# A change to a kernel

A Trainium2 kernel in Tile. Each change is traced through the code before it is run; then its result is given, and at the end why.

## The inputs

From the reference program:

~~~python
D_MODEL = 1024
BATCH = 1
SEQ = 512
DEPTH = 2
N_MIXERS = 2
EPS = 1e-6
HYENA_ORDER = 2
HYENA_EMB_DIM = 33
HYENA_BANDS = (HYENA_EMB_DIM - 1) // 2
HYENA_FILTER_HIDDEN = 64
HYENA_SHORT_CONV = 3
HYENA_FAST_DECAY_PCT = 0.3
HYENA_SLOW_DECAY_PCT = 1.5
HYENA_DECAY_TARGET = 1e-2
HYENA_N_DIRS = 2
MLA_HEADS = 8
QK_NOPE = 128
QK_ROPE = 64
V_HEAD = 128
Q_LORA = 256
KV_LORA = 128
ROPE_THETA = 10000.0
Q_BLOCK = 128
SOFTMAX_SCALE = 1.0 / math.sqrt(QK_NOPE + QK_ROPE)
N_EXPERTS = 16
EXPERT_FF = 1024
EC_CAPACITY_FACTOR = 2
kernel_name = 'hybrid_hyena_mla_ecmoe_encoder'
~~~

The reference program's inputs, by name, type and shape:

~~~text
x: float32 [1, 512, 1024]
c: float32 [1, 1024]
positions: int32 [1, 512]
ada_w: float32 [2, 1024, 6144]
ada_b: float32 [2, 6144]
norm_mix_g: float32 [2, 1024]
norm_ffn_g: float32 [2, 1024]
hy_w_in: float32 [1, 1024, 3072]
hy_b_in: float32 [1, 3072]
hy_conv_w: float32 [1, 3, 3072]
hy_conv_b: float32 [1, 3072]
hy_f_w1: float32 [1, 33, 64]
hy_f_b1: float32 [1, 64]
hy_f_w2: float32 [1, 64, 64]
hy_f_b2: float32 [1, 64]
hy_f_w3: float32 [1, 64, 2048]
hy_f_freq: float32 [1, 64]
hy_f_bias: float32 [1, 1, 1024]
hy_w_out: float32 [1, 1024, 1024]
hy_b_out: float32 [1, 1024]
mla_w_in: float32 [1, 1024, 448]
mla_q_norm_g: float32 [1, 256]
mla_w_qb: float32 [1, 256, 1536]
mla_kv_norm_g: float32 [1, 128]
mla_w_kvb: float32 [1, 128, 2048]
mla_w_out: float32 [1, 1024, 1024]
moe_w_router: float32 [2, 1024, 16]
moe_w_gate: float32 [2, 16, 1024, 1024]
moe_w_up: float32 [2, 16, 1024, 1024]
moe_w_down: float32 [2, 16, 1024, 1024]
final_norm_g: float32 [1024]
~~~

## The kernel

This version passes the check below. Parts that the changes do not touch are left out, as marked.

~~~python
import math
from contextlib import ExitStack
import concourse.bass as bass
import concourse.tile as tile
# ... lines 5 to 10 stand in the diff
AF = mybir.ActivationFunctionType
OP = mybir.AluOpType
AX = mybir.AxisListType
P = 128
D = 1024
T = 512
NC = T // P
KD = D // P
HL = 512
EPS = 1e-6
NE = 16
CAP = 64
FF = 1024
HEADS = 8
SM_SCALE = 1.0 / math.sqrt(192.0)
TWO_PI = 2.0 * math.pi
MAGIC = 12582912.0
PI_A = 6.28125
PI_B = 0.0019340515136718750
PI_C = TWO_PI - PI_A - PI_B
def build(tc, ins, out, dbg=None):
    nc = tc.nc
    ctx = ExitStack()
    with ctx:
        _build(ctx, tc, nc, ins, out, dbg)
# ... lines 36 to 50 stand in the diff
        return psp.tile([P, HL], FT, name=name, tag="bk")
    def tap(name, ap):
        if dbg and name in dbg:
            nc.sync.dma_start(dbg[name], ap)
    def dram(name):
# ... lines 56 to 61 stand in the diff
    wf = sm.tile([P, 2, 64], FT, name="wf")
    V.memset(wf, 0.0)
    load(wf[0:33, 0, :], dram("hy_f_w1")[0])
    load(wf[0:64, 1, :], dram("hy_f_w2")[0])
    fb = sm.tile([64, 3], FT, name="fb")
    with nc.allow_non_contiguous_dma(reason="small columns"):
        for i, n in enumerate(("hy_f_b1", "hy_f_b2", "hy_f_freq")):
            load(fb[:, i:i + 1], dram(n)[0].rearrange("(p o) -> p o", o=1))
    v2 = t2("v2", [P, P])
    load(v2[0:8], dram("c")[0].rearrange("(a p) -> a p", p=P))
    load(v2[8:24], dram("norm_mix_g").rearrange("l (a p) -> (l a) p", p=P))
    load(v2[24:40], dram("norm_ffn_g").rearrange("l (a p) -> (l a) p", p=P))
    load(v2[40:42], dram("mla_q_norm_g")[0].rearrange("(a p) -> a p", p=P))
    load(v2[42:43], dram("mla_kv_norm_g")[0].rearrange("(a p) -> a p", p=P))
    v3 = t2("v3", [P, P])
    load(v3[4:100], dram("ada_b").rearrange("l (a p) -> (l a) p", p=P))
    pos_i = sm.tile([4, P], I32, name="pos_i")
    load(pos_i, dram("positions")[0].rearrange("(a p) -> a p", p=P))
    V.tensor_copy(v3[0:4], pos_i)
    v1 = t2("v1", [P, P])
    load(v1[0:24], dram("hy_b_in")[0].rearrange("(a p) -> a p", p=P))
    load(v1[24:96], dram("hy_conv_w")[0].rearrange("w (a p) -> (w a) p", p=P))
    load(v1[96:120], dram("hy_conv_b")[0].rearrange("(a p) -> a p", p=P))
    fbias = t4([P, D], "fbias")
    load(fbias[0:1], dram("hy_f_bias")[0])
    tq = sm.tile([P, 4], FT, name="tq")
    load(tq, dram("k_tq"))
    dl = t4([P, D], "dl")
    load(dl, dram("k_delta").rearrange("(o n) -> o n", o=1).to_broadcast([P, D]))
    w3s = slot([P, 2048], "w3s")
    V.memset(w3s, 0.0)
    load(w3s[0:64, :], dram("hy_f_w3")[0])
    dft = slot([P, 4, 4, P], "dft")
    load(dft, dram("k_dft").rearrange("s r q m -> q s r m"))
    Cm, Sm, IC, IS = (dft[:, i] for i in range(4))
    ada_q = []
    ada_acc = {}
    def ada_load(l, g, k):
        w_v = dram("ada_w")[l].rearrange("(k p) n -> p k n", p=P)
        w = slot([P, 2048], "ada_w")
        load(w, w_v[:, k, g * 2048:(g + 1) * 2048])
        ada_q.append((l, g, k, w))
    for k in range(4):
        ada_load(0, 0, k)
    x_sb = per.tile([P, NC, D], FT, name="x_sb")
# ... lines 107 to 116 left out
    ident = per.tile([P, P], FT, name="ident")
# ... lines 118 to 121 left out
    G.iota(iota1, pattern=[[1, CAP]], base=1, channel_multiplier=0, allow_small_or_imprecise_dtypes=True)
# ... lines 123 to 125 left out
    G.iota(tri, pattern=[[1, P]], base=0, channel_multiplier=-1, allow_small_or_imprecise_dtypes=True)
    V.tensor_scalar(tri, tri, 0.0, None, op0=OP.is_ge)
# ... lines 128 to 131 left out
    Sn = t2("Sn", [P, 4, P])
# ... lines 133 to 145 left out
    b_in = cols1[:, 0:24]
    cw = [cols1[:, 24 + 24 * i:48 + 24 * i] for i in range(3)]
    cb = cols1[:, 96:120]
    gmix = [cols2[:, 8 + 8 * l:16 + 8 * l] for l in range(2)]
    gffn = [cols2[:, 24 + 8 * l:32 + 8 * l] for l in range(2)]
# ... lines 151 to 153 left out
    mods = {}
    def ada_step():
# ... lines 156 to 159 left out
        for j in range(4):
            TE.matmul(acc[32 * j:32 * j + 32, :], csr[:, k, :], w[:, j * HL:(j + 1) * HL],
                      start=(k == 0), stop=(k == KD - 1))
        if k == KD - 1:
            row = t2("adarow")
            S.copy(row, acc)
            return lambda: ada_cols(l, g, row)
        return None
    def ada_cols(l, g, row):
        pt = bank("adat")
        for i in range(4):
            TE.transpose(pt[:, i * P:(i + 1) * P], row[:, i * P:(i + 1) * P], ident)
        col = per.tile([P, 4, 4], FT, name=f"mod{l}{g}")
        o = l * 48 + g * 16
        V.tensor_add(col, pt.rearrange("p (i j x) -> p j i x", i=4, x=32)[:, :, :, 0],
                     ab[:, o:o + 16].rearrange("p (j i) -> p j i", i=4))
        mods[l, g] = col.rearrange("p j i -> p (j i)")
    def bcast_cols(col8):
        dst = per.tile([P, D], FT, name="gbc", tag="gbc")
        for h in range(2):
            pb = bank("bc")
            for i in range(4):
                k = h * 4 + i
                dg = sm.tile([P, P], FT, name="dgp", tag="dgp", bufs=2)
                V.tensor_scalar(dg, ident, col8[:, k:k + 1], None, op0=OP.mult)
                TE.matmul(pb[:, i * P:(i + 1) * P], ones, dg, start=True, stop=True)
            S.copy(dst[:, h * HL:(h + 1) * HL], pb)
        return dst
    def scale_cols(col8, g, name):
        a = per.tile([P, KD], FT, name=name)
        V.scalar_tensor_tensor(a, col8, 1.0, g, op0=OP.add, op1=OP.mult)
        return a
    def rstd_of(src, n, width, name):
        ss = sm.tile([P, n], FT, name=name + "_ss")
        for c in range(n):
            scr = t2("scr").bitcast(BF16)
            S.activation(scr[:, 0:width], src(c), AF.Square, accum_out=ss[:, c:c + 1])
        r = sm.tile([P, n], FT, name=name + "_r")
        V.tensor_scalar(r, ss, 1.0 / width, EPS, op0=OP.mult, op1=OP.add)
        G.tensor_tensor(r, r, half[:, 0:n], op=OP.pow)
        return r
    def diags(r, n):
        dg = t2("dg", [P, 4, P])
        for c in range(n):
# ... lines 204 to 223 stand in the diff
        V.tensor_scalar(kf, kf, MAGIC, None, op0=OP.add)
        V.tensor_scalar(kf, kf, -MAGIC, None, op0=OP.add)
        V.scalar_tensor_tensor(dst, kf, -PI_A, a, op0=OP.mult, op1=OP.add)
        V.scalar_tensor_tensor(dst, kf, -PI_B, dst, op0=OP.mult, op1=OP.add)
        if shift:
            V.tensor_scalar(dst, dst, shift, None, op0=OP.add)
        V.scalar_tensor_tensor(dst, kf, -PI_C, dst, op0=OP.mult, op1=OP.add)
        V.tensor_scalar(dst, dst, math.pi, -math.pi, op0=OP.min, op1=OP.max)
    cur = zf
    for i in range(2):
        pb = bank("f")
        TE.matmul(pb[0:64, :], wf[:, i, :], cur, start=True, stop=True)
        ang = t2("fang")
        V.tensor_scalar(ang[0:64], pb[0:64, :], fb[:, i:i + 1], fb[:, 2:3], op0=OP.add, op1=OP.mult)
        red = t2("fred")
        reduce_angle(red[0:64], ang[0:64], 0.0, [64, HL])
        cur = t2("fh")
        V.memset(cur, 0.0)
        S.activation(cur[0:64], red[0:64], AF.Sin)
    S.activation(csr, cols2[:, 0:8, None].to_broadcast([P, KD, 32]), AF.Silu)
    hfb = [[slot([P, 4, HL], f"hfb{d}{h}") for h in range(2)] for d in range(2)]
    for r in range(4):
        dec = t4([P, D], "dec")
        S.activation(dec, dl, AF.Exp, scale=tq[:, r:r + 1])
        for h in range(2):
            sl = slice(h * HL, (h + 1) * HL)
            pair = []
            for d in range(2):
                pb = bank("f3")
                TE.matmul(pb, cur[:, r * P:(r + 1) * P], w3s[:, d * D + h * HL:d * D + (h + 1) * HL], start=True, stop=True)
                dst = t2("fd") if r % 2 == 0 else hfb[d][h][:, r, :]
                V.tensor_mul(dst, pb, dec[:, sl])
                pair.append(dst)
            if r == 0:
                V.tensor_add(pair[0][0:1], pair[0][0:1], fbias[0:1, sl])
                V.memset(pair[1][0:1], 0.0)
            if r % 2 == 0:
                G.tensor_tensor(hfb[0][h][:, r, :], pair[0], pair[1], op=OP.add)
                V.tensor_tensor(hfb[1][h][:, r, :], pair[0], pair[1], op=OP.subtract)
        ada_step()
        if r % 2:
# ... lines 265 to 325 stand in the diff
            if fins:
                fins.pop(0)()
            if ada_q:
                f = ada_step()
# ... lines 330 to 421 stand in the diff
        V.tensor_mul(tm, pb, g1bc[:, sl])
        V.tensor_add(x_sb[:, c, sl], x_sb[:, c, sl], tm)
    def load_wo(w_dram):
        w_v = w_dram.rearrange("(k p) n -> p k n", p=P)
        ws = []
        for a in range(4):
            w = slot([P, 2, D], "wo")
# ... lines 429 to 443 stand in the diff
        def __init__(self, l):
            self.items = [(l, n, e, a) for e in range(NE) for n in ("moe_w_gate", "moe_w_up", "moe_w_down") for a in range(4)]
            self.tiles = []
        def fetch(self, n):
            while len(self.tiles) < min(n, len(self.items)):
                l, name, e, a = self.items[len(self.tiles)]
                w = slot([P, 2, FF], "w")
                load(w, dram(name)[l, e].rearrange("(k p) n -> p k n", p=P)[:, 2 * a:2 * a + 2, :])
                self.tiles.append(w)
        def get(self, e, m):
            self.fetch((e * 3 + m + 1) * 4)
            ts = self.tiles[(e * 3 + m) * 4:(e * 3 + m) * 4 + 4]
            return lambda k: ts[k // 2][:, k % 2, :]
    def moe_prep(l, A2, B2):
        wra = t2("wra", [P, KD, 32])
        V.memset(wra, 0.0)
        TT(wra[:, :, 0:NE], wrs[:, l], A2[:, :, None].to_broadcast([P, KD, NE]), op=OP.mult)
        B2r = t4([P, KD, P], "B2r")
        V.tensor_copy(B2r, B2[:, :, None].to_broadcast([P, KD, P]))
        pbz = bank("rb")
        for k in range(KD):
            TE.matmul(pbz[:, 0:NE], B2r[:, k, :], wrs[:, l, k, :], start=(k == 0), stop=(k == KD - 1))
        rb = sm.tile([P, NE], FT, name="rbias")
        V.tensor_copy(rb, pbz[:, 0:NE])
        return wra, rb
    def x1T_chunk(xT, ss, c):
        for kh in range(2):
            pt = bank("x1t")
            for i in range(4):
                k = kh * 4 + i
                TE.transpose(pt[:, i * P:(i + 1) * P], x_sb[:, c, k * P:(k + 1) * P], ident)
            (V.tensor_copy if kh else S.copy)(xT[kh][:, :, c * P:(c + 1) * P], pt.rearrange("p (i q) -> p i q", i=4))
        scr = t2("scr").bitcast(BF16)
        S.activation(scr[:, 0:D], x_sb[:, c, :], AF.Square, accum_out=ss[:, c:c + 1])
    def rstd_fin(ss):
        r = sm.tile([P, NC], FT, name="xn_r")
# ... lines 480 to 486 stand in the diff
        for rr in range(2):
            for j in range(4):
                k = rr * 4 + j
                TE.matmul(pl[32 * j:32 * j + 32, :], wra[:, k, :], xT[k // 4][:, k % 4, :], start=(rr == 0), stop=(rr == 1))
        part = t2("lpart")
        V.tensor_copy(part, pl)
        pl2 = bank("lg2")
        for c in range(NC):
            TE.matmul(pl2[:, c * NE:(c + 1) * NE], part[:, c * P:(c + 1) * P], sel16, start=True, stop=True)
        lg = sm.tile([P, NC, NE], FT, name="lgt")
        for c in range(NC):
            V.scalar_tensor_tensor(lg[:, c, :], pl2[:, c * NE:(c + 1) * NE], r[:, c:c + 1], rb, op0=OP.mult, op1=OP.add)
        mx = sm.tile([P, NC], FT, name="lmx")
        V.tensor_reduce(out=mx, in_=lg, op=OP.max, axis=AX.X)
        TT(lg, lg, mx[:, :, None].to_broadcast([P, NC, NE]), op=OP.subtract)
        S.activation(lg, lg, AF.Exp)
        V.tensor_reduce(out=mx, in_=lg, op=OP.add, axis=AX.X)
        V.reciprocal(mx, mx)
        TT(lg, lg, mx[:, :, None].to_broadcast([P, NC, NE]), op=OP.mult)
        pa = bank("aff")
        for c in range(NC):
            TE.transpose(pa[0:NE, c * P:(c + 1) * P], lg[:, c, :], ident)
# ... lines 509 to 514 stand in the diff
            V.match_replace(out=aff[0:NE], in_to_replace=v8, in_values=aff[0:NE], imm_value=-1.0)
        V.tensor_scalar(aff[0:NE], aff[0:NE], 0.0, None, op0=OP.is_lt)
        pm = bank("pm")
        for c in range(NC):
            TE.transpose(pm[:, c * NE:(c + 1) * NE], aff[0:NE, c * P:(c + 1) * P], ident[0:NE, 0:NE])
        mT = sm.tile([P, NC, NE], FT, name="mT")
        mTf = mT.rearrange("p c e -> p (c e)")
        V.tensor_copy(mTf, pm[:, 0:NC * NE])
        pf = bank("pf")
        TE.matmul(pf[:, 0:NC * NE], tri, mTf, start=True, stop=False)
        for c in range(1, NC):
            TE.matmul(pf[:, c * NE:NC * NE], ones, mTf[:, 0:(NC - c) * NE], start=False, stop=(c == NC - 1))
        sv = sm.tile([P, NC, NE], FT, name="sv")
        V.tensor_mul(sv.rearrange("p c e -> p (c e)"), pf[:, 0:NC * NE], mTf)
        xn = [slot([P, 2, D], "xn2") for _ in range(2)]
        for c in range(NC):
            S.activation(xn[c // 2][:, c % 2, :], x_sb[:, c, :], AF.Copy, scale=r[:, c:c + 1])
        gb = []
        def gather(pr):
            ohT = t2("ohT", [P, NC, 2, CAP])
            TT(ohT, iota1[:, None, None, :].to_broadcast([P, NC, 2, CAP]),
               sv[:, :, 2 * pr:2 * pr + 2, None].to_broadcast([P, NC, 2, CAP]), op=OP.is_equal)
            xs = t4([P, KD, P], "xs")
            for kh in range(2):
                pg = bank("pg")
                for i in range(4):
                    k = kh * 4 + i
# ... lines 542 to 544 left out
                for i in range(4):
                    k = kh * 4 + i
                    if i % 2:
                        V.tensor_scalar(xs[:, k, :], pg[:, i * P:(i + 1) * P], A2[:, k:k + 1], B2[:, k:k + 1], op0=OP.mult, op1=OP.add)
                    else:
                        S.activation(xs[:, k, :], pg[:, i * P:(i + 1) * P], AF.Identity, bias=B2[:, k:k + 1], scale=A2[:, k:k + 1])
            return ohT, xs
        def scatter_hots(pr, ohT):
            og = t4([P, NC, 3, CAP], "og")
            TT(og[:, :, 0:2], ohT, lg[:, :, 2 * pr:2 * pr + 2, None].to_broadcast([P, NC, 2, CAP]), op=OP.mult)
            V.tensor_copy(og[:, :, 2], og[:, :, 0])
            oh = []
            for sw in range(2):
                po = bank("oh")
# ... lines 559 to 578 left out
        def hid_T(sg):
# ... lines 580 to 582 left out
            hT = t2("hT", [P, 4, 2, CAP])
            S.copy(hT.rearrange("p i f c -> p (i f c)"), ph)
            return hT
        def down(e, q, hT, pye):
            wd = ws.get(e, 2)
            for k in range(KD):
                f, i = divmod(k, 4)
                for dh in range(2):
                    po = 64 * (q ^ dh)
                    TE.matmul(pye[dh][po:po + 64, :], hT[:, i, f, :], wd(k)[:, dh * HL:(dh + 1) * HL],
                              start=(k == 0), stop=(k == KD - 1))
        def scatter(pye, oh, last):
            yes = []
            for dh in range(2):
                ye = t2("ye")
                V.tensor_mul(ye, pye[dh], gb[0][:, dh * HL:(dh + 1) * HL])
                yes.append(ye)
            for c in range(NC):
                for dh in range(2):
                    pb = bank("sc")
                    TE.matmul(pb, oh[dh][:, c * P:(c + 1) * P], yes[dh], start=True, stop=True)
                    sl = slice(dh * HL, (dh + 1) * HL)
                    V.tensor_add(x_sb[:, c, sl], x_sb[:, c, sl], pb)
# ... lines 606 to 608 left out
        gb.append(bcast_cols(g2))
        for pr in range(NE // 2):
            ohT, xs = cur_g
            pye = [bank("pye") for _ in range(2)]
# ... lines 613 to 616 left out
            hT = hid_T(sg)
            down(2 * pr, 0, hT, pye)
            sg = gate_up(2 * pr + 1, xs, 1)
            hT = hid_T(sg)
            down(2 * pr + 1, 1, hT, pye)
            lastc = None
            if pr + 1 == NE // 2:
                ss = sm.tile([P, NC], FT, name="xss", tag="xss", bufs=2)
                def lastc(c):
                    scr = t2("scr").bitcast(BF16)
                    S.activation(scr[:, 0:D], x_sb[:, c, :], AF.Square, accum_out=ss[:, c:c + 1])
# ... lines 628 to 638 stand in the diff
    G.tensor_mul(bo, bo, g1bc)
    for c in range(NC):
        G.tensor_add(x_sb[:, c, :], x_sb[:, c, :], bo)
# ... lines 642 to 676 stand in the diff
    angf = ang.rearrange("p c f -> p (c f)")
    rot = t2("rot", [P, 2, NC, 32])
    sn, co = rot[:, 0], rot[:, 1]
    for dst, sh in ((sn, 0.0), (co, math.pi / 2)):
# ... lines 681 to 694 stand in the diff
    dq = diags(rq, NC)
    lat = slot([P, 3, T], "lat")
    for i in (2, 0, 1):
        pt = bank("lat")
        for c in range(NC):
            TE.matmul(pt[:, c * P:(c + 1) * P], a_sb[:, c, i * P:(i + 1) * P], (dq, dq, dk)[i][:, c, :], start=True, stop=True)
        V.tensor_scalar(lat[:, i, :], pt, (gq[:, 0:1], gq[:, 1:2], gkv)[i], None, op0=OP.mult)
    def rope(dst, src, n, c):
        cb_ = co[:, c, None, None, :].to_broadcast([P, n, 2, 32])
        sb_ = sn[:, c, None, None, :].to_broadcast([P, n, 2, 32])
        tc_, ts_ = t2("rc", [P, HL // 64, 2, 32]), t2("rs", [P, HL // 64, 2, 32])
        TT(tc_[:, 0:n], src, cb_, op=OP.mult)
# ... lines 707 to 712 stand in the diff
        for h in range(2):
# ... lines 714 to 726 stand in the diff
        for k in range(2):
            pe_v = wqs[k].rearrange("p (h x) -> p h x", x=192)[:, :, 128:192]
# ... lines 729 to 758 stand in the diff
    LOOK = 2
# ... lines 760 to 769 stand in the diff
        pe = t2("pe")
        S.activation(pe, pb, AF.Exp, scale=SM_SCALE, bias=st[:, 0:1], accum_out=st[:, 1:2])
        V.reciprocal(st[:, 2:3], st[:, 1:2])
        V.tensor_scalar(pe, pe, st[:, 2:3], None, op0=OP.mult)
        return pe
    def probs_T(i, pe):
        hd, qc = divmod(i, NC)
        if qc == 0:
            pTs[hd] = slot([P, NC, T], "pT")
        pt = bank("pt")
        for kc in range(NC):
            TE.transpose(pt[:, kc * P:(kc + 1) * P], pe[:, kc * P:(kc + 1) * P], ident)
        V.tensor_copy(pTs[hd][:, :, qc * P:(qc + 1) * P], pt.rearrange("p (i q) -> p i q", i=4))
    def values(hd):
# ... lines 784 to 796 stand in the diff
            probs_T(j, pes.pop(j))
# ... lines 798 to 808 stand in the diff
    load(fg, dram("final_norm_g").rearrange("(o n) -> o n", o=1).to_broadcast([P, D]))
    rf = rstd_fin(ss)
    o_v = out[0].rearrange("(c p) d -> p c d", p=P)
    for c in range(NC):
        V.scalar_tensor_tensor(x_sb[:, c, :], x_sb[:, c, :], rf[:, c:c + 1], fg, op0=OP.mult, op1=OP.mult)
        load(o_v[:, c], x_sb[:, c])
def shape_constants():
    import numpy as np
    f32 = np.float32
    L = T
    th = math.pi * (2 * np.arange(P) + 1) / 1024.0
# ... lines 820 to 830 left out
    order = n.reshape(-1)
    k_zf = np.ascontiguousarray(z[order].T)
    lo = math.log(1e-2) / 0.3
    hi = math.log(1e-2) / 1.5
    k_delta = np.abs(np.linspace(lo, hi, D, dtype=f32))
    k_tq = np.ascontiguousarray(-t[n].T)
    k_invf = (f32(10000.0) ** (-np.arange(0, 64, 2, dtype=f32) / f32(64))).astype(f32)
    return {"k_dft": k_dft, "k_zf": k_zf, "k_delta": k_delta, "k_tq": k_tq, "k_invf": k_invf}
_INS = ['x', 'c', 'positions', 'ada_w', 'ada_b', 'norm_mix_g', 'norm_ffn_g', 'hy_w_in', 'hy_b_in', 'hy_conv_w',
        'hy_conv_b', 'hy_f_w1', 'hy_f_b1', 'hy_f_w2', 'hy_f_b2', 'hy_f_w3', 'hy_f_freq', 'hy_f_bias', 'hy_w_out',
        'hy_b_out', 'mla_w_in', 'mla_q_norm_g', 'mla_w_qb', 'mla_kv_norm_g', 'mla_w_kvb', 'mla_w_out',
# ... lines 842 to 858 left out
~~~

## The check

Each version is built for the chip and then run in the instruction-level simulator with its race detector on. The run must end, and the outputs must be finite and agree with the reference within bounds. A version can fail by a data race, a semaphore race, a deadlock, NaN or inf, wrong values, a read of memory that it has not written, or a refusal by the build. The simulator fills memory that was never written with NaN and refuses most reads of bytes that still belong to an earlier tile. Tile gives a tile its slot at its first write; tiles of one tag take their slots in the order in which the code first writes them, while other ready work may be reordered; a deadlock over slots is found when the kernel is built. The race detector takes semaphore waits and drains, with what follows from them, as order. Queue order serves between TensorE's matmuls and transposes, except in the row-tile case below; on another engine it does not order a compute instruction's write after an earlier compute instruction's read, whatever the distance. It also counts as data races, when nothing orders them, two engines on one PSUM bank and 32-partition quadrant, reads included; two matmuls from different row tiles of one tiling mode into one bank and quadrant; and two Pool instructions in which different Q7 cores both read or both write the same 16 partitions, the cores being counted from each operand's start partition. A wait on an engine's compute instruction covers its earlier compute instructions. Most reads of SBUF or PSUM bytes last written under another tensor's name are refused, padding included.

## Change 1, to the kernel above

~~~diff
--- before.py
+++ after.py
@@ -5,6 +5,7 @@
 from concourse import mybir
 from concourse.masks import make_identity
 FT = mybir.dt.float32
+FR = mybir.dt.float32r
 BF16 = mybir.dt.bfloat16
 I32 = mybir.dt.int32
 U32 = mybir.dt.uint32
@@ -36,15 +37,15 @@
 def _build(ctx, tc, nc, I, out, dbg):
     V, S, G, TE = nc.vector, nc.scalar, nc.gpsimd, nc.tensor
     per = ctx.enter_context(tc.tile_pool(name="per", bufs=1))
-    big = ctx.enter_context(tc.tile_pool(name="big", bufs=18))
-    med = ctx.enter_context(tc.tile_pool(name="med", bufs=3))
-    t2p = ctx.enter_context(tc.tile_pool(name="t2p", bufs=11))
+    big = ctx.enter_context(tc.tile_pool(name="big", bufs=17))
+    med = ctx.enter_context(tc.tile_pool(name="med", bufs=4))
+    t2p = ctx.enter_context(tc.tile_pool(name="t2p", bufs=12))
     sm = ctx.enter_context(tc.tile_pool(name="sm", bufs=1))
     psp = ctx.enter_context(tc.tile_pool(name="psp", bufs=8, space=bass.MemoryType.PSUM))
-    def slot(shape, name):
-        return big.tile(shape, FT, name=name, tag="S")
-    def t2(name, shape=None):
-        return t2p.tile(shape or [P, HL], FT, name=name, tag="t2")
+    def slot(shape, name, dt=FT):
+        return big.tile(shape, dt, name=name, tag="S")
+    def t2(name, shape=None, dt=FT):
+        return t2p.tile(shape or [P, HL], dt, name=name, tag="t2")
     def t4(shape, name):
         return med.tile(shape, FT, name=name, tag="t4")
     def bank(name="bk"):
@@ -56,6 +57,15 @@
         return I[name]
     TT = V.tensor_tensor
     load = nc.sync.dma_start
+    def split(hi, lo, src):
+        S.copy(hi, src)
+        TT(lo, src, hi.bitcast(FT), op=OP.subtract)
+    def mm3(ps, terms):
+        n = len(terms)
+        for i, (ah, al, bh, bl) in enumerate(terms):
+            TE.matmul(ps, ah, bh, start=(i == 0), stop=False)
+            TE.matmul(ps, ah, bl, start=False, stop=False)
+            TE.matmul(ps, al, bh, start=False, stop=(i == n - 1))
     zf = t2("zf")
     V.memset(zf, 0.0)
     load(zf[0:33, :], dram("k_zf"))
@@ -204,20 +214,16 @@
             V.tensor_scalar(dg[:, c, :], ident, r[:, c:c + 1], None, op0=OP.mult)
         return dg
     def normed_T(A, B, dg):
-        hs = []
-        for kh in range(2):
-            hT = slot([P, 4, T], "hmT")
-            hs.append(hT)
-            for i in range(4):
-                k = kh * 4 + i
-                pt = bank("hmt")
-                for c in range(NC):
-                    TE.matmul(pt[:, c * P:(c + 1) * P], x_sb[:, c, k * P:(k + 1) * P], dg[:, c, :], start=True, stop=True)
-                if k % 2:
-                    V.tensor_scalar(hT[:, i, :], pt, A[:, k:k + 1], B[:, k:k + 1], op0=OP.mult, op1=OP.add)
-                else:
-                    S.activation(hT[:, i, :], pt, AF.Identity, bias=B[:, k:k + 1], scale=A[:, k:k + 1])
-        return lambda k: hs[k // 4][:, k % 4, :]
+        hi = [slot([P, 4, T], "hmh", FR) for _ in range(2)]
+        lo = [slot([P, 4, T], "hml", FR) for _ in range(2)]
+        for k in range(KD):
+            pt = bank("hmt")
+            for c in range(NC):
+                TE.matmul(pt[:, c * P:(c + 1) * P], x_sb[:, c, k * P:(k + 1) * P], dg[:, c, :], start=True, stop=True)
+            full = t2("hmf")
+            V.tensor_scalar(full, pt, A[:, k:k + 1], B[:, k:k + 1], op0=OP.mult, op1=OP.add)
+            split(hi[k // 4][:, k % 4, :], lo[k // 4][:, k % 4, :], full)
+        return lambda k: (hi[k // 4][:, k % 4, :], lo[k // 4][:, k % 4, :])
     def reduce_angle(dst, a, shift, shape):
         kf = t2("kf")[0:shape[0], 0:shape[1]]
         V.tensor_scalar(kf, a, 1.0 / TWO_PI, shift / TWO_PI, op0=OP.mult, op1=OP.add)
@@ -265,61 +271,60 @@
             ada_step()
     NQ = 4
     QW = D // NQ
-    def butterflies(E, dst):
-        e = [E(r) for r in range(4)]
-        ab_, cd = [], []
-        for i, o in ((0, ab_), (1, cd)):
-            cp = t2("ecp")
-            S.copy(cp, e[i + 2])
-            for op in (OP.add, OP.subtract):
-                t = t2("bf", [P, 2, QW])
-                TT(t.rearrange("p s n -> p (s n)"), e[i], cp, op=op)
-                o.append(t)
-        (a, bb), (c, d) = ab_, cd
-        TT(dst[:, 0], a, c, op=OP.add)
-        TT(dst[:, 1], a, c, op=OP.subtract)
+    def butterflies(b01, b23, dst):
+        cp = t2("ecp")
+        S.copy(cp, b23)
+        sm_, df = t2("bsum", [P, 2, 2, P]), t2("bdif", [P, 2, 2, P])
+        TT(sm_.rearrange("p a s n -> p (a s n)"), b01, cp, op=OP.add)
+        TT(df.rearrange("p a s n -> p (a s n)"), b01, cp, op=OP.subtract)
+        TT(dst[:, 0], sm_[:, 0], sm_[:, 1], op=OP.add)
+        TT(dst[:, 1], sm_[:, 0], sm_[:, 1], op=OP.subtract)
+        bb, d = df[:, 0], df[:, 1]
         TT(dst[:, 2, 0], bb[:, 0], d[:, 1], op=OP.subtract)
         TT(dst[:, 2, 1], bb[:, 1], d[:, 0], op=OP.add)
         TT(dst[:, 3, 0], bb[:, 0], d[:, 1], op=OP.add)
         TT(dst[:, 3, 1], bb[:, 1], d[:, 0], op=OP.subtract)
     Ks = []
-    def filter_quarter(q):
-        h, o = divmod(q * QW, HL)
-        sl = slice(o, o + QW)
-        def EK(r):
+    def filter_chunk(ch):
+        h, o = divmod(ch * P, HL)
+        sl = slice(o, o + P)
+        if ch % 2 == 0:
+            Ks.append(slot([P, 2, 4, 2, P], "K"))
+        pbs = [bank("ek") for _ in range(2)]
+        for r in range(4):
             rb = (4 - r) % 4
-            pb = bank("ek")
+            pc_, ps_ = (pbs[r // 2][:, (r % 2) * 256 + j * P:(r % 2) * 256 + (j + 1) * P] for j in range(2))
             if r % 2 == 0:
-                TE.matmul(pb[:, 0:QW], Cm[:, r, :], hfb[0][h][:, r, sl], start=True, stop=True)
-                TE.matmul(pb[:, QW:], Sm[:, r, :], hfb[1][h][:, r, sl], start=True, stop=True)
+                TE.matmul(pc_, Cm[:, r, :], hfb[0][h][:, r, sl], start=True, stop=True)
+                TE.matmul(ps_, Sm[:, r, :], hfb[1][h][:, r, sl], start=True, stop=True)
             else:
-                TE.matmul(pb[:, 0:QW], Cm[:, r, :], hfb[0][h][:, r, sl], start=True, stop=False)
-                TE.matmul(pb[:, 0:QW], Cm[:, rb, :], hfb[1][h][:, rb, sl], start=False, stop=True)
-                TE.matmul(pb[:, QW:], Sm[:, r, :], hfb[0][h][:, r, sl], start=True, stop=False)
-                TE.matmul(pb[:, QW:], Sn[:, rb, :], hfb[1][h][:, rb, sl], start=False, stop=True)
-            return pb
-        kt = slot([P, 4, 2, QW], f"K{q}")
-        butterflies(EK, kt)
-        Ks.append(kt)
-    filter_quarter(0)
+                TE.matmul(pc_, Cm[:, r, :], hfb[0][h][:, r, sl], start=True, stop=False)
+                TE.matmul(pc_, Cm[:, rb, :], hfb[1][h][:, rb, sl], start=False, stop=True)
+                TE.matmul(ps_, Sm[:, r, :], hfb[0][h][:, r, sl], start=True, stop=False)
+                TE.matmul(ps_, Sn[:, rb, :], hfb[1][h][:, rb, sl], start=False, stop=True)
+        butterflies(pbs[0], pbs[1], Ks[-1][:, ch % 2])
+    filter_chunk(0)
+    filter_chunk(1)
     ada_step()
-    filter_quarter(1)
+    filter_chunk(2)
     fin = ada_step()
     r0 = rstd_of(lambda c: x_sb[:, c, :], NC, D, "xn")
     dg0 = diags(r0, NC)
-    filter_quarter(2)
+    filter_chunk(3)
     fin()
     sh1, sc1 = mods[0, 0][:, 0:8], mods[0, 0][:, 8:16]
     A1 = scale_cols(sc1, gmix[0], "A1")
-    filter_quarter(3)
+    for ch in range(4, KD):
+        filter_chunk(ch)
+    w1b = per.tile([P, 24], FT, name="w1b")
+    V.tensor_mul(w1b, cw[1], b_in)
+    V.tensor_add(w1b, w1b, cb)
     win_v = dram("hy_w_in")[0].rearrange("(k p) n -> p k n", p=P)
     def load_win(col):
         w = slot([P, KD, QW], "win")
         load(w, win_v[:, :, col:col + QW])
         return w
-    def load_quarter(q):
-        return [load_win(o + q * QW) for o in (2 * D, D, 0)]
-    todo = [(0, 1, k) for k in range(KD)] + [(0, 2, k) for k in range(KD)] + [(1, g, k) for g in range(3) for k in range(KD)]
+    todo = [(0, g, k) for g in (1, 2) for k in range(KD)]
     fins = []
     def fill(n):
         for _ in range(n):
@@ -330,92 +335,104 @@
                 if f:
                     fins.append(f)
     def conv_chunk(w, wi, cc, dst):
+        ws = slot([P, 2, KD, P], "wsp", FR)
+        split(ws[:, 0], ws[:, 1], w[:, :, wi * P:(wi + 1) * P])
         pb = bank("u")
-        for k in range(KD):
-            TE.matmul(pb, w[:, k, wi * P:(wi + 1) * P], hm(k), start=(k == 0), stop=(k == KD - 1))
+        mm3(pb, [(ws[:, 0, k], ws[:, 1, k], *hm(k)) for k in range(KD)])
         pd = t2("pad", [P, T + 2])
         G.memset(pd[:, 0:T + 2:T + 1], 0.0)
         S.activation(pd[:, 1:T + 1], pb, AF.Identity, bias=b_in[:, cc:cc + 1])
-        V.tensor_scalar(dst, pd[:, 1:T + 1], cw[1][:, cc:cc + 1], cb[:, cc:cc + 1], op0=OP.mult, op1=OP.add)
+        S.activation(dst, pb, AF.Identity, bias=w1b[:, cc:cc + 1], scale=cw[1][:, cc:cc + 1])
         V.scalar_tensor_tensor(dst, pd[:, 0:T], cw[0][:, cc:cc + 1], dst, op0=OP.mult, op1=OP.add)
         V.scalar_tensor_tensor(dst, pd[:, 2:T + 2], cw[2][:, cc:cc + 1], dst, op0=OP.mult, op1=OP.add)
-    def z_T(zt, z, i):
+    def z_T(z):
         pz = bank("pz")
         zv = z.rearrange("p (q r) -> p r q", r=4)
         for r in range(4):
             TE.transpose(pz[:, r * P:(r + 1) * P], zv[:, r, :], ident)
-        S.copy(zt[:, :, i * P:(i + 1) * P], pz.rearrange("p (r q) -> p r q", r=4))
-    def z_dft(q, zt):
-        def EZ(r):
-            pb = bank("ez")
-            TE.matmul(pb[:, 0:QW], Cm[:, r, :], zt[:, r, :], start=True, stop=True)
-            TE.matmul(pb[:, QW:], Sm[:, r, :], zt[:, r, :], start=True, stop=True)
-            return pb
-        Pz = slot([P, 4, 2, QW], "Pz")
-        butterflies(EZ, Pz)
-        K = Ks[q]
-        M = slot([P, 4, 2, QW], "Mz")
-        Y = slot([P, 4, 2, QW], "Yz")
+        zt = t2("zt", [P, 4, P])
+        S.copy(zt.rearrange("p r n -> p (r n)"), pz)
+        return zt
+    def z_dft(ch, zt):
+        pbs = [bank("ez") for _ in range(2)]
+        for r in range(4):
+            for j, M in ((0, Cm), (1, Sm)):
+                o = (r % 2) * 256 + j * P
+                TE.matmul(pbs[r // 2][:, o:o + P], M[:, r, :], zt[:, r, :], start=True, stop=True)
+        Pz = t4([P, 4, 2, P], "Pz")
+        butterflies(pbs[0], pbs[1], Pz)
+        K = Ks[ch // 2][:, ch % 2]
+        M = t4([P, 4, 2, P], "Mz")
+        Y = t4([P, 4, 2, P], "Yz")
         TT(M, Pz, K, op=OP.mult)
         TT(Y[:, :, 0], M[:, :, 0], M[:, :, 1], op=OP.subtract)
         TT(M[:, :, 0], Pz[:, :, 0], K[:, :, 1], op=OP.mult)
         TT(M[:, :, 1], Pz[:, :, 1], K[:, :, 0], op=OP.mult)
         TT(Y[:, :, 1], M[:, :, 0], M[:, :, 1], op=OP.add)
-        Sg = M
+        Sg, Gz = M, Pz
         TT(Sg[:, 0::2], Y[:, 0::2], Y[:, 1::2], op=OP.add)
         TT(Sg[:, 1::2], Y[:, 0::2], Y[:, 1::2], op=OP.subtract)
-        TT(Y[:, 0], Sg[:, 0], Sg[:, 2], op=OP.add)
-        TT(Y[:, 2], Sg[:, 0], Sg[:, 2], op=OP.subtract)
-        TT(Y[:, 1, 0], Sg[:, 1, 0], Sg[:, 3, 1], op=OP.add)
-        TT(Y[:, 1, 1], Sg[:, 1, 1], Sg[:, 3, 0], op=OP.subtract)
-        TT(Y[:, 3, 0], Sg[:, 1, 0], Sg[:, 3, 1], op=OP.subtract)
-        TT(Y[:, 3, 1], Sg[:, 1, 1], Sg[:, 3, 0], op=OP.add)
-        return Y
-    def inverse(Gq, ch):
-        i = ch % 2
+        gt = TT if ch >= 6 else G.tensor_tensor
+        gt(Gz[:, 0], Sg[:, 0], Sg[:, 2], op=OP.add)
+        gt(Gz[:, 2], Sg[:, 0], Sg[:, 2], op=OP.subtract)
+        gt(Gz[:, 1, 0], Sg[:, 1, 0], Sg[:, 3, 1], op=OP.add)
+        gt(Gz[:, 1, 1], Sg[:, 1, 1], Sg[:, 3, 0], op=OP.subtract)
+        gt(Gz[:, 3, 0], Sg[:, 1, 0], Sg[:, 3, 1], op=OP.subtract)
+        gt(Gz[:, 3, 1], Sg[:, 1, 1], Sg[:, 3, 0], op=OP.add)
+        return Gz
+    yTs = []
+    def inverse(ch, Gz, x0):
         py = bank("py")
         for r in range(4):
             for g, M in ((0, IC), (1, IS)):
-                TE.matmul(py[:, r * P:(r + 1) * P], Gq[:, r, g, i * P:(i + 1) * P], M[:, r, :],
-                          start=(g == 0), stop=(g == 1))
-        yv = yT[ch // 4][:, ch % 4, :].rearrange("p (q r) -> p r q", r=4)
-        V.tensor_mul(yv, py.rearrange("p (r q) -> p r q", r=4), yv)
-    wq_next = load_quarter(0)
+                TE.matmul(py[:, r * P:(r + 1) * P], Gz[:, r, g], M[:, r, :], start=(g == 0), stop=(g == 1))
+        if ch % 2 == 0:
+            yTs.append(slot([P, 2, 2, T], "yT", FR))
+        xv = x0.rearrange("p (q r) -> p r q", r=4)
+        TT(xv, py.rearrange("p (r q) -> p r q", r=4), xv, op=OP.mult)
+        split(yTs[-1][:, ch % 2, 0], yTs[-1][:, ch % 2, 1], x0)
+    raws = {}
+    order = [(o, q) for q in range(NQ) for o in (2, 1, 0)]
+    def fetch_raw(n):
+        while len(raws) < min(n, len(order)):
+            o, q = order[len(raws)]
+            raws[o, q] = load_win(o * D + q * QW)
+            for _ in range(1 + len(raws) % 2):
+                if todo and len(raws) > 2:
+                    ada_load(*todo.pop(0))
+    fetch_raw(2)
     hm = normed_T(A1, sh1, dg0)
-    yT = [slot([P, 4, T], f"yT{i}") for i in range(2)]
     pend = []
     for q in range(NQ):
-        wv, wx, w0 = wq_next
-        for a in todo[10 * q:10 * q + 5]:
-            ada_load(*a)
-        if q + 1 < NQ:
-            wq_next = load_quarter(q + 1)
-        for a in todo[10 * q + 5:10 * q + 10]:
-            ada_load(*a)
-        zt = t4([P, 4, QW], "zt")
-        zq = []
+        zs, x0s = [], []
+        for i in range(2):
+            fetch_raw(3 * q + 2 + i)
+            ch = 2 * q + i
+            cv = t2("cv")
+            conv_chunk(raws[2, q], i, 16 + ch, cv)
+            if pend and q + 1 == NQ:
+                inverse(*pend.pop(0))
+            fill(1)
+            cx = t2("cx")
+            fetch_raw(3 * q + 3 + i)
+            conv_chunk(raws[1, q], i, 8 + ch, cx)
+            V.tensor_mul(cv, cv, cx)
+            zs.append(cv)
+            if pend:
+                inverse(*pend.pop(0))
+            if i:
+                zt = z_T(zs[0])
+            fill(1)
         for i in range(2):
             ch = 2 * q + i
-            cv = t2("cv")
-            conv_chunk(wv, i, 16 + ch, cv)
-            if zq:
-                z_T(*zq.pop())
+            fetch_raw(3 * q + 4 + i)
+            x0 = t2("x0")
+            conv_chunk(raws[0, q], i, ch, x0)
+            Gz = z_dft(ch, zt)
+            if i == 0:
+                zt = z_T(zs[1])
+            pend.append((ch, Gz, x0))
             fill(1)
-            cx = t2("cx")
-            conv_chunk(wx, i, 8 + ch, cx)
-            z = t2("z")
-            V.tensor_mul(z, cv, cx)
-            zq.append((zt, z, i))
-            if pend:
-                inverse(pend[0], ch - 2)
-            fill(1)
-        conv_chunk(w0, 0, 2 * q, yT[q // 2][:, (2 * q) % 4, :])
-        z_T(*zq.pop())
-        fill(2)
-        Gq = z_dft(q, zt)
-        conv_chunk(w0, 1, 2 * q + 1, yT[q // 2][:, (2 * q + 1) % 4, :])
-        fill(2)
-        pend = [Gq]
     def add_gated(c, h, pb, g1bc):
         sl = slice(h * HL, (h + 1) * HL)
         tm = t2("tm")
@@ -429,15 +446,41 @@
             load(w, w_v[:, 2 * a:2 * a + 2, :])
             ws.append(w)
         return ws
-    def out_proj(lhs, ws, g1bc, after):
-        for c in range(NC):
-            for h in range(2):
+    def split_wo(ws):
+        wh, wl = [], []
+        for w in ws:
+            h, lo = slot([P, 2, D], "woh", FR), slot([P, 2, D], "wol", FR)
+            split(h, lo, w)
+            wh.append(h)
+            wl.append(lo)
+        return wh, wl
+    def out_proj(lhs, ws, g1bc, mid, after):
+        wh, wl = ws
+        def term(k, c, h):
+            ah, al = lhs(k)
+            cs_, hs_ = slice(c * P, (c + 1) * P), slice(h * HL, (h + 1) * HL)
+            return ah[:, cs_], al[:, cs_], wh[k // 2][:, k % 2, hs_], wl[k // 2][:, k % 2, hs_]
+        def part(pb, c, h, ks):
+            for k in ks:
+                ah, al, bh, bl = term(k, c, h)
+                TE.matmul(pb, ah, bh, start=(k == 0), stop=False)
+                TE.matmul(pb, ah, bl, start=False, stop=False)
+                TE.matmul(pb, al, bh, start=False, stop=(k == KD - 1))
+        ch = [(c, h) for c in range(NC) for h in range(2)]
+        first = {}
+        for c, h in ch[:4]:
+            first[c, h] = bank("po")
+            part(first[c, h], c, h, range(KD - 2))
+        mid()
+        for c, h in ch:
+            if (c, h) in first:
+                pb = first[c, h]
+                part(pb, c, h, range(KD - 2, KD))
+            else:
                 pb = bank("po")
-                for k in range(KD):
-                    TE.matmul(pb, lhs(k)[:, c * P:(c + 1) * P], ws[k // 2][:, k % 2, h * HL:(h + 1) * HL],
-                              start=(k == 0), stop=(k == KD - 1))
-                add_gated(c, h, pb, g1bc)
-            if c:
+                part(pb, c, h, range(KD))
+            add_gated(c, h, pb, g1bc)
+            if c and h:
                 after(c - 1)
         after(NC - 1)
     class WeightStream:
@@ -480,7 +523,7 @@
         V.tensor_scalar(r, ss, 1.0 / D, EPS, op0=OP.mult, op1=OP.add)
         G.tensor_tensor(r, r, half[:, 0:NC], op=OP.pow)
         return r
-    def moe(l, A2, B2, g2, prep, xT, ss, ws):
+    def moe(l, A2, B2, g2, prep, xT, ss, ws, window=None):
         wra, rb = prep
         r = rstd_fin(ss)
         pl = bank("lg")
@@ -509,6 +552,8 @@
         aff = t2("aff")
         V.tensor_copy(aff[0:NE], pa[0:NE, :])
         tap(f"aff{l}", aff[0:NE])
+        if window:
+            window()
         for i in range(CAP // 8):
             v8 = sm.tile([NE, 8], FT, name="v8", bufs=2)
             V.max(out=v8, in_=aff[0:NE])
@@ -628,11 +673,12 @@
             scatter(pye, oh, lastc)
             cur_g = nxt
         return ss
-    wos = load_wo(dram("hy_w_out")[0])
+    while todo:
+        ada_load(*todo.pop(0))
+    wos = split_wo(load_wo(dram("hy_w_out")[0]))
     stream0 = WeightStream(0)
-    for f in fins:
-        f()
-    fins.clear()
+    while ada_q or fins:
+        fill(1)
     g1bc = bcast_cols(mods[0, 1][:, 0:8])
     bo = t4([P, D], "bo")
     load(bo, dram("hy_b_out").to_broadcast([P, D]))
@@ -642,35 +688,43 @@
     A2 = scale_cols(mods[0, 2][:, 0:8], gffn[0], "A2")
     B2 = mods[0, 1][:, 8:16]
     prep = moe_prep(0, A2, B2)
-    while ada_q:
-        fill(1)
-    fill(1)
-    inverse(pend[0], 6)
-    inverse(pend[0], 7)
-    tap("yT", yT[0])
-    stream0.fetch(10)
     xT = [slot([P, 4, T], "x1T") for _ in range(2)]
+    stream0.fetch(5)
+    for k in range(KD):
+        ada_load(1, 0, k)
     ss = sm.tile([P, NC], FT, name="xss", tag="xss", bufs=2)
-    out_proj(lambda k: yT[k // 4][:, k % 4, :], wos, g1bc, lambda c: x1T_chunk(xT, ss, c))
+    def last_inverses():
+        while pend:
+            inverse(*pend.pop(0))
+    out_proj(lambda k: (yTs[k // 2][:, k % 2, 0], yTs[k // 2][:, k % 2, 1]), wos, g1bc, last_inverses,
+             lambda c: x1T_chunk(xT, ss, c))
     tap("x1", x_sb)
-    ss = moe(0, A2, B2, mods[0, 2][:, 8:16], prep, xT, ss, stream0)
+    def ada_window():
+        while ada_q or fins:
+            fill(1)
+    ss = moe(0, A2, B2, mods[0, 2][:, 8:16], prep, xT, ss, stream0, ada_window)
     tap("x2", x_sb)
-    m10, m11, m12 = (mods[1, g] for g in range(3))
+    m10 = mods[1, 0]
     A1b = scale_cols(m10[:, 8:16], gmix[1], "A1b")
-    A2b = scale_cols(m12[:, 0:8], gffn[1], "A2b")
-    B2b = m11[:, 8:16]
     win1 = []
     for a in range(2):
         w = slot([P, 4, 448], "mwin")
         load(w, dram("mla_w_in")[0].rearrange("(k p) n -> p k n", p=P)[:, 4 * a:4 * a + 4, :])
         win1.append(w)
+    for k in range(3):
+        ada_load(1, 1, k)
+    wkv = slot([P, 2048], "mwkv")
+    load(wkv, dram("mla_w_kvb")[0])
     wqs = []
     for a in range(2):
         w = slot([P, 1536], "mwq")
         load(w, dram("mla_w_qb")[0][a * P:(a + 1) * P, :])
         wqs.append(w)
-    wkv = slot([P, 2048], "mwkv")
-    load(wkv, dram("mla_w_kvb")[0])
+    todo = [(1, 1, k) for k in range(3, KD)] + [(1, 2, k) for k in range(KD)]
+    def ada_more(n):
+        for _ in range(n):
+            if todo:
+                ada_load(*todo.pop(0))
     ang = t2("ang", [P, NC, 32])
     for c in range(NC):
         V.tensor_scalar(ang[:, c, :], ivf, pos_c[:, c:c + 1], None, op0=OP.mult)
@@ -681,14 +735,21 @@
         df = dst.rearrange("p c f -> p (c f)")
         reduce_angle(df, angf, sh, [P, NC * 32])
         S.activation(df, df, AF.Sin)
-    g1bc = bcast_cols(m11[:, 0:8])
-    hm = normed_T(A1b, m10[:, 0:8], diags(rstd_fin(ss), NC))
+    win_s = []
+    for w in win1:
+        h, lo = slot([P, 4, 448], "mwh", FR), slot([P, 4, 448], "mwl", FR)
+        split(h, lo, w)
+        win_s.append((h, lo))
+    dg1 = diags(rstd_fin(ss), NC)
+    fill(3)
+    hm = normed_T(A1b, m10[:, 0:8], dg1)
+    ada_more(5)
     a_sb = slot([P, NC, 448], "a_sb")
     for c in range(NC):
         pb = bank("a")
-        for k in range(KD):
-            TE.matmul(pb[:, 0:448], hm(k)[:, c * P:(c + 1) * P], win1[k // 4][:, k % 4, :], start=(k == 0), stop=(k == KD - 1))
+        mm3(pb[:, 0:448], [(*(t[:, c * P:(c + 1) * P] for t in hm(k)), *(t[:, k % 4, :] for t in win_s[k // 4])) for k in range(KD)])
         S.copy(a_sb[:, c, :], pb[:, 0:448])
+        fill(1)
     rk = rstd_of(lambda c: a_sb[:, c, 256:384], NC, 128, "kv")
     rq = rstd_of(lambda c: a_sb[:, c, 0:256], NC, 256, "q")
     dk = diags(rk, NC)
@@ -707,6 +768,7 @@
         TT(ts_[:, 0:n], src, sb_, op=OP.mult)
         TT(dst[:, :, 0], tc_[:, 0:n, 0], ts_[:, 0:n, 1], op=OP.subtract)
         TT(dst[:, :, 1], tc_[:, 0:n, 1], ts_[:, 0:n, 0], op=OP.add)
+    fill(2)
     vt = [slot([P, 2, D], "vt") for _ in range(2)]
     wv_v = wkv.rearrange("p (h s x) -> p h s x", h=8, s=2)[:, :, 1, :]
     for c in range(NC):
@@ -714,13 +776,11 @@
             pb = bank("v")
             TE.matmul(pb.rearrange("p (h x) -> p h x", x=P), lat[:, 2, c * P:(c + 1) * P], wv_v[:, 4 * h:4 * h + 4, :], start=True, stop=True)
             S.copy(vt[c // 2][:, c % 2, h * HL:(h + 1) * HL], pb)
-    kp2 = t4([P, 2, T], "kp2")
-    V.memset(kp2, 0.0)
     kr = t2("kr", [P, NC, 2, 2, 32])
     for c in range(NC):
         rope(kr[:, c, 0:1], a_sb[:, c, 384:448].rearrange("p (n s f) -> p n s f", n=1, s=2), 1, c)
         V.tensor_copy(kr[:, c, 1], kr[:, c, 0])
-    qpT = slot([P, 4, T], "qpT")
+    qps = [slot([P, 4, T], "qps", FR) for _ in range(2)]
     qrs = []
     for c in range(NC):
         pb = bank("qpe")
@@ -729,30 +789,40 @@
             TE.matmul(pb.rearrange("p (h x) -> p h x", x=64), lat[:, k, c * P:(c + 1) * P], pe_v, start=(k == 0), stop=(k == 1))
         qr = t2("qr", [P, 8, 2, 32])
         rope(qr, pb.rearrange("p (n s f) -> p n s f", s=2, f=32), 8, c)
-        qrs.append(qr)
+        qd = t4([P, 8, 2, 64], "qd")
+        S.copy(qd, qr.rearrange("p n s f -> p n (s f)")[:, :, None, :].to_broadcast([P, 8, 2, 64]))
+        qrs.append(qd)
     def head_qk(hd):
-        qn, kn = t2("qn"), t2("kn")
+        res = []
         pb = bank("qn")
         for k in range(2):
             TE.matmul(pb, wqs[k][:, hd * 192:hd * 192 + 128], lat[:, k, :], start=(k == 0), stop=(k == 1))
-        S.copy(qn, pb)
+        res.append(pb)
         pb = bank("kn")
         TE.matmul(pb, wkv[:, hd * 256:hd * 256 + 128], lat[:, 2, :], start=True, stop=True)
-        S.copy(kn, pb)
-        return qn, kn
+        res.append(pb)
+        out_ = []
+        for pb in res:
+            h, lo = t2("qkh", None, FR), t2("qkl", None, FR)
+            split(h, lo, pb)
+            out_ += [h, lo]
+        return out_
     hqk = {0: head_qk(0)}
     pk = bank("kpe")
     for c in range(NC):
         TE.transpose(pk[:, c * P:(c + 1) * P], kr[:, c].rearrange("p n s f -> p (n s f)"), ident)
-    V.tensor_copy(kp2[0:64, 0, :], pk[0:64, :])
-    V.tensor_copy(kp2[64:128, 1, :], pk[64:128, :])
+    kph, kpl = t2("kph", None, FR), t2("kpl", None, FR)
+    split(kph, kpl, pk)
     for c in range(NC):
-        pt = bank("qpt")
-        qf = qrs[c].rearrange("p n s f -> p (n s f)")
-        for i in range(4):
-            TE.transpose(pt[:, i * P:(i + 1) * P], qf[:, i * P:(i + 1) * P], ident)
-        V.tensor_copy(qpT[:, :, c * P:(c + 1) * P], pt.rearrange("p (i q) -> p i q", i=4))
-    oT = [slot([P, 4, T], "oT") for _ in range(2)]
+        for g in range(2):
+            pt = bank("qpt")
+            for i in range(4):
+                TE.transpose(pt[:, i * P:(i + 1) * P], qrs[c][:, 4 * g + i].rearrange("p a f -> p (a f)"), ident)
+            dst = qps[g][:, :, c * P:(c + 1) * P]
+            pv = pt.rearrange("p (i q) -> p i q", i=4)
+            S.copy(dst, pv)
+            TT(dst[64:128], pv[64:128], dst[64:128].bitcast(FT), op=OP.subtract)
+    oT = []
     wos = load_wo(dram("mla_w_out")[0])
     stream1 = WeightStream(1)
     pTs = {}
@@ -760,10 +830,14 @@
     def scores(i):
         hd, qc = divmod(i, NC)
         qs = slice(qc * P, (qc + 1) * P)
-        qn, kn = hqk[hd]
+        qh, ql, kh, kl = hqk[hd]
         pb = bank("s")
-        TE.matmul(pb, qn[:, qs], kn, start=True, stop=False)
-        TE.matmul(pb, qpT[:, hd // 2, qs], kp2[:, hd % 2, :], start=False, stop=True)
+        qp = qps[hd // 4][:, hd % 4, qs]
+        TE.matmul(pb, qh[:, qs], kh, start=True, stop=False)
+        TE.matmul(pb, qh[:, qs], kl, start=False, stop=False)
+        TE.matmul(pb, ql[:, qs], kh, start=False, stop=False)
+        TE.matmul(pb, qp, kph, start=False, stop=False)
+        TE.matmul(pb, qp, kpl, start=False, stop=True)
         st = sm.tile([P, 3], FT, name="st", bufs=4)
         V.tensor_reduce(out=st[:, 0:1], in_=pb, op=OP.max, axis=AX.X)
         V.tensor_scalar(st[:, 0:1], st[:, 0:1], -SM_SCALE, None, op0=OP.mult)
@@ -784,13 +858,18 @@
         po = bank("o")
         for kc in range(NC):
             TE.matmul(po, vt[kc // 2][:, kc % 2, hd * P:(hd + 1) * P], pTs[hd][:, kc, :], start=(kc == 0), stop=(kc == NC - 1))
-        S.copy(oT[hd // 4][:, hd % 4, :], po)
+        if hd % 2 == 0:
+            oT.append(slot([P, 2, 2, T], "oT", FR))
+        split(oT[-1][:, hd % 2, 0], oT[-1][:, hd % 2, 1], po)
     pes = {}
     n = HEADS * NC
     for i in range(n + LOOK + 1):
         if i < n:
             if i % NC == 2 and i // NC + 1 < HEADS:
                 hqk[i // NC + 1] = head_qk(i // NC + 1)
+            if i % 2:
+                ada_more(1)
+                fill(1)
             pes[i] = scores(i)
         j = i - LOOK
         if 0 <= j < n:
@@ -798,11 +877,20 @@
         j -= 1
         if j >= 0 and j % NC == NC - 1:
             values(j // NC)
+    while todo or ada_q or fins:
+        ada_more(1)
+        fill(1)
+    m11, m12 = mods[1, 1], mods[1, 2]
+    A2b = scale_cols(m12[:, 0:8], gffn[1], "A2b")
+    B2b = m11[:, 8:16]
+    wos = split_wo(wos)
+    g1bc = bcast_cols(m11[:, 0:8])
     prep = moe_prep(1, A2b, B2b)
-    stream1.fetch(14)
     xT = [slot([P, 4, T], "x1T") for _ in range(2)]
+    stream1.fetch(10)
     ss = sm.tile([P, NC], FT, name="xss", tag="xss", bufs=2)
-    out_proj(lambda k: oT[k // 4][:, k % 4, :], wos, g1bc, lambda c: x1T_chunk(xT, ss, c))
+    out_proj(lambda k: (oT[k // 2][:, k % 2, 0], oT[k // 2][:, k % 2, 1]), wos, g1bc, lambda: None,
+             lambda c: x1T_chunk(xT, ss, c))
     tap("x3", x_sb)
     ss = moe(1, A2b, B2b, m12[:, 8:16], prep, xT, ss, stream1)
     fg = t4([P, D], "fg")
~~~

### Trace

1. The hunks, in order.
 - Header: `FR`; pools go to S 17, t4 4, t2 12 slots; `slot` and `t2` take a dtype; `split` and `mm3` are added.
 - `normed_T`: two "hmh" and two "hml" S tiles, and "hmf" in t2.
 - Filter: chunks of 128 columns; four "K" tiles of [P,2,4,2,P]; two "ek" banks per chunk; `w1b`.
 - Conv, z and inverse: "wsp" (S), "zt" (t2), Pz/M/Y (t4), "yT" (S, one per two chunks), part of the inverse on Pool.
 - Main loop: `fetch_raw` and `pend` with (ch, Gz, x0).
 - `out_proj`: split weights "woh"/"wol", four "po" banks opened early, then `mid()`.
 - `moe`: a `window` callback.
 - Layer 0 tail: `split_wo`, `stream0.fetch(5)`, eight `ada_load(1, 0, k)`, then `out_proj` with `last_inverses`.
 - MLA: split weights, q/k pairs in t2, "qps", "qd", "oT" pairs, ada work among the scores, a new tail.

2. Space: S loses 8192 bytes per partition, t4 gains 4096, and t2 gains one slot of about 2056 bytes ("pad" is 514 floats). `w1b` adds 96. The sum falls. "K" is 2*4*2*128*4 = 8192 bytes, as is "yT" (2*2*512*4); both fit a slot.

3. Are the new operands legal? `split` writes `hi` with `S.copy`, and `TT(lo, src, hi.bitcast(FT), ...)` reads at most one PSUM operand. The bytes of `hi` are written under the same tile name before the bitcast reads them. `mm3` opens with `start=(i == 0)` and pairs FR with FR. The Pool instructions in `z_dft` touch only t4 tiles in SBUF, and the Trainium skill's PSUM page forbids Pool only PSUM. No fault here.

4. Filter and K layout. `pbs[0]` holds r=0,1 and `pbs[1]` holds r=2,3, each as [r][cos/sin][128]. The sum gives e0+e2 and e1+e3, the difference bb and d. `dst[:, 0]` = sum of sums, `dst[:, 1]` = their difference: the old a, c, bb, d algebra is kept. In the ek bank, each column range closes its group before the next opens, so a later `start` clearing the bank's bits harms no open sum.

5. Inverse: is `Gz = Pz` safe? The last reads of Pz as data are the two `M` products; the Gz writes follow in code, and Tile tracks that write after read. Sg is M, Y is last read for Sg. Values agree with the old form.

6. t4 in the loop: `pend` holds Gz of an even chunk while the odd chunk takes Pz, M, Y: 1+3 = 4 slots, exactly the pool. Both are popped in the next quarter's first loop before its `z_dft`. At the end two remain (6 and 7); `bo` and "B2r" make 4. That closes.

7. Which chunks remain in `pend`? After q=2 it is [4, 5]. At q=3, i=0, the `q + 1 == NQ` pop takes 4 and the later `if pend` takes 5. The second loop appends 6 and 7. So three yT tiles exist (0/1, 2/3, 4/5); the fourth is made by `yTs.append(...)` in `inverse(6)`, which runs inside `last_inverses`.

8. S in the main loop: dft 1, hm 4, K 4 (each K replaced by a yT later), about 3 raws, wsp 1, ada at most 2: 15. Raws 3 to 12 bring 2 or 1 ada tiles each, 15 of 16, and `fill` consumes them. No cycle.

9. S at the tail of layer 0. hm, K and raws have their last readers in the loop. `split_wo(load_wo(...))` makes four woh and four wol; the raw "wo" tiles free after their split. The leftover ada(0,2) tile is drained by `while ada_q or fins: fill(1)`. Live then: dft 1, yT 3, woh/wol 8 = 12. `stream0.fetch(5)` brings 5 more: 17 of 17.

10. The next S first writes in code are eight `ada_load(1, 0, k)`, then the fourth yT, then the two x1T. What can free slots for them?
 - dft: its last readers are the `py` matmuls of chunks 6 and 7, which need only Gz, dft and banks, so one slot can come free. The first ada tile takes it.
 - w (5): read only in `moe`, after `out_proj`.
 - woh/wol and yT 0–2: read in `out_proj` up to c=3, and each column's group ends with `part(pb, c, h, range(KD - 2, KD))`, where k=6,7 reads `yTs[3]`.
 - The ada tile itself: read by `ada_step` in `ada_window`, inside `moe`.

11. Could the ada matmuls be pulled ahead, since they need only `csr` and `w`? Their accumulator is a tile of the "bk" tag, started at (1,0,0) in the window. Its first write follows the x1t and logits banks in code. The first x1t bank is written by transposes of `x_sb[:, 0]`, which wait for `add_gated` of po(0,·), hence for k=6,7 and `yTs[3]`. So the bank cannot come earlier.

12. Could yT's fourth tile be written ahead of the ada loads? Tiles of one tag are first written in code order, and both its `slot()` call and its first write (`S.copy(hi, src)` in `split`) stand after the eight loads. The second to eighth ada tiles need seven more slots; none frees. The cycle is: ada tile 2 waits for a slot; the slots wait for `out_proj`; `out_proj` waits for `yTs[3]`; `yTs[3]` waits behind ada tile 2.

13. Does the same count wrongly condemn the old code? There dft 1, Gq 1, yT 2, wo 4, fetch 10 made exactly 18, and x1T took the slots of dft and Gq. In the old layer 1, oT 2 + wo 4 + 14 weights exceeded 18, but `out_proj` needed no new S tile: blocked x1T copies hold only 2+2 banks until the last po is done, and wo then frees. The new code differs in that a matmul operand sits behind the loads.

14. The MLA part, briefly: win1 2, ada 3, wkv 1, wqs 2, win_s 4 leave 10 once win1 is split; hm makes 14, `fill(3)` drops to 11, `ada_more(5)` gives 16, a_sb 17. It fits. Layer 1's tail has all four oT tiles written before the stream's loads, so there `out_proj` can finish.

15. Weighing: arithmetic, operands and t2/t4 show no fault in the printed lines. The slot cycle before layer 0's `out_proj` does not depend on timing, and the build should find it. Unprinted lines could only add S tiles, not lend slots. The forecast is a deadlock over tag "S".

Verdict before the run: it deadlocks (chance of passing: 17 in 100).

### Result

The version deadlocked.

~~~text
DeadlockException: Deadlock detected!
Tile dgp_2646 (needed by I-2647, InstTensorScalarPtr from kernel.py::194) is waiting for a slot of tag 'dgp' (without tag= or offset=, a tile's tag is its name) of pool 'sm' (bufs=2); all of that tag's slots are held by dgp_2640, dgp_2643.
Tile ada_w_2148 (needed by I-2149, InstDMACopy from kernel.py::112) is waiting for a slot of tag 'S' of pool 'big' (bufs=17); all of that tag's slots are held by ada_w_2146, w_2136, w_2138, w_2140, w_2142, w_2144, woh_2051, woh_2055, woh_2059, woh_2063, wol_2052, wol_2056, wol_2060, wol_2064, yT_1060, yT_1429, yT_1746.
If the tiles on a line above must be live at the same time, raise bufs= for their tag or give some of them another tag.
  line 943, in kernel: with tile.TileContext(nc) as tc:
~~~

## Trying a fix

Step 12 found this. ada_w_2148 is its second ada tile; ada_w_2146 took the slot dft left, and with five w, four woh, four wol and three yT fills 17. The dgp line is likely downstream. The eight loads must follow out_proj, which frees slots; ada_window still consumes them.

~~~diff
--- before.py
+++ after.py
@@ -691,6 +691,4 @@
     xT = [slot([P, 4, T], "x1T") for _ in range(2)]
     stream0.fetch(5)
-    for k in range(KD):
-        ada_load(1, 0, k)
     ss = sm.tile([P, NC], FT, name="xss", tag="xss", bufs=2)
     def last_inverses():
@@ -699,4 +697,6 @@
     out_proj(lambda k: (yTs[k // 2][:, k % 2, 0], yTs[k // 2][:, k % 2, 1]), wos, g1bc, last_inverses,
              lambda c: x1T_chunk(xT, ss, c))
+    for k in range(KD):
+        ada_load(1, 0, k)
     tap("x1", x_sb)
     def ada_window():
~~~

The fourth yT now takes the slot of dft. The two x1T wait while out_proj ends, their blocked copies holding at most four banks beside the last two po tiles. Then five w, two x1T, eight ada and two xn2 make exactly 17. Attention reaches 17 as well, though ada, pT and head tiles there drain independently. A fault in the MLA part, hidden until now, is the main risk. Chance of passing: 72 in 100.

The patched version passed the check.

The run confirms that nothing else in this version fails the check; it was not run on a chip. The patch cures the deadlock and keeps `ada_window`, giving up the ada loads' place ahead of `out_proj`. "The eight loads must follow out_proj" is too strong: they need only follow the fourth `yT`'s first write, for instance at the end of `last_inverses`. That place was not tried.

## Why change 1 failed

The check's description gives the rule: tiles of one tag are first written in code order, so a blocked first write holds back every later one of its tag. The version before the change was safe because `conv_chunk` first wrote both `yT` tiles in the main loop, ahead of `stream0.fetch(10)`, and `inverse` only multiplied into them in place. Moving the `slot()` call alone would not help: the first write stays in `split`.

On a chip. The build stops while the instructions are being ordered, so no program exists and nothing reaches a chip.

On a chip. The build stops while the instructions are being ordered, so no program exists and nothing reaches a chip.

The trace in hindsight. The trace's forecast was right; steps 9, 10 and 12 decided it. The absence of `dft` from the holders bears out step 10's "one slot can come free". Step 14 has one false sequence: "hm makes 14, `fill(3)` drops to 11". `fill(3)` comes before `normed_T`, so 10 falls to 7 and hm then makes 11; the later 16 and 17 stand. Step 10 also says that each group ends with `part(pb, c, h, range(KD - 2, KD))`, which holds only for the first four; the other four call `part(pb, c, h, range(KD))`, which reads `yTs[3]` too, so the cycle stands. Step 11's "bk" accumulator rests on left-out lines of `ada_step`, and step 15's "Unprinted lines could only add S tiles" is a guess. The trace did not foresee the `dgp` line. Step 14's view that layer 1's tail can finish is borne out by the patched version, which leaves that tail as it was.

To carry over. When tiles of one tag, such as prefetch loads, are first written ahead of another tile of that tag, count the slots live there and check that the later tile's first write does not stand behind writes that wait for slots which only a reader of that later tile can free. Count from the first write, since moving a tile() call changes nothing.
